# A change to a kernel

A Trainium2 kernel in raw Bass for eight cores. Each change is traced through the code before it is run; then its result is given, and at the end why.

## The inputs

From the reference program:

~~~python
D_MODEL = 2048
BATCH = 2
SEQ = 4096
DEPTH = 1
DEC_BATCH = 8
DEC_SEQ = 64
PAST_LEN = 4096
N_HEADS = 8
HEAD_DIM = 128
ATTN_W = N_HEADS * HEAD_DIM
CONV_CH = D_MODEL - ATTN_W
CONV_WIDTH = 3
IN_COLS = 3 * ATTN_W + 3 * CONV_CH
D_FF = ((8 * D_MODEL + 3 * 256 - 1) // (3 * 256)) * 256
QBLOCK = 128
EPS = 1e-6
def setup_inputs(seed: int = 0) -> dict:
    key = jax.random.key(seed)
    ks = jax.random.split(key, 20)
    f32 = jnp.float32
    nrm = lambda k, shape, s: jax.random.normal(k, shape, f32) * s
    return {
        "x_prompt": nrm(ks[0], (BATCH, SEQ, D_MODEL), 1.0),
        "x_sample": nrm(ks[1], (DEC_BATCH, DEC_SEQ, D_MODEL), 1.0),
        "cache_k": nrm(ks[2], (DEPTH, DEC_BATCH, PAST_LEN, N_HEADS, HEAD_DIM), 1.0),
        "cache_v": nrm(ks[3], (DEPTH, DEC_BATCH, PAST_LEN, N_HEADS, HEAD_DIM), 1.0),
        "state_conv": nrm(ks[4], (DEPTH, DEC_BATCH, CONV_WIDTH - 1, CONV_CH), 1.0),
        "g_norm1": 1.0 + nrm(ks[5], (DEPTH, D_MODEL), 0.01),
        "w_in": nrm(ks[6], (DEPTH, D_MODEL, IN_COLS), D_MODEL ** -0.5),
        "g_q": 1.0 + nrm(ks[7], (DEPTH, HEAD_DIM), 0.01),
        "g_k": 1.0 + nrm(ks[8], (DEPTH, HEAD_DIM), 0.01),
        "conv_w": nrm(ks[9], (DEPTH, CONV_WIDTH, CONV_CH), CONV_WIDTH ** -0.5),
        "g_attn_out": 1.0 + nrm(ks[10], (DEPTH, ATTN_W), 0.01),
        "g_conv_out": 1.0 + nrm(ks[11], (DEPTH, CONV_CH), 0.01),
        "w_out": nrm(ks[12], (DEPTH, D_MODEL, D_MODEL), D_MODEL ** -0.5),
        "g_norm2": 1.0 + nrm(ks[13], (DEPTH, D_MODEL), 0.01),
        "w_gate": nrm(ks[14], (DEPTH, D_MODEL, D_FF), D_MODEL ** -0.5),
        "w_up": nrm(ks[15], (DEPTH, D_MODEL, D_FF), D_MODEL ** -0.5),
        "w_down": nrm(ks[16], (DEPTH, D_FF, D_MODEL), D_FF ** -0.5),
    }
~~~

## The kernel

This version passes the check below. Parts that the changes do not touch are left out, as marked.

~~~python
import contextlib
import numpy as np
import ml_dtypes
import concourse.bass as bass
import concourse.mybir as mybir
from concourse.bass_utils import run_bass_kernel_spmd
F32 = mybir.dt.float32
BF = mybir.dt.bfloat16
AF = mybir.ActivationFunctionType
ALU = mybir.AluOpType
EPS = 1e-6
NEG = -30000.0
D = 2048
DFF = 5632
NOWN = 1088
NCV = 8 * 130 + 64
class Chain:
    def __init__(self, eng, sem):
        self.eng, self.sem, self.n = eng, sem, 0
    def step(self, ins):
        self.n += 1
        ins.then_inc(self.sem, 1)
    def settle(self):
        if self.n:
            self.eng.wait_ge(self.sem, self.n)
def build():
# ... lines 27 to 30 left out
    def dout(name, shape, dt=F32):
        d[name] = nc.dram_tensor(name, list(shape), dt, kind="ExternalOutput").ap()
    def dtmp(name, shape, dt):
        d[name] = nc.dram_tensor(name, list(shape), dt, kind="Internal").ap()
    din("x_ctx", [4096, D]); din("x_own", [1024, D]); din("x_smp", [64, D]); din("ck", [4096, 1024]); din("cv", [4096, 1024])
    din("w_in", [D, 6144]); din("w_out", [D, D]); din("w_gate", [D, DFF]); din("w_up", [D, DFF])
    din("w_down", [DFF, D])
    din("g1bc", [128, D]); din("g2bc", [128, D]); din("gqbc", [128, 128]); din("gkbc", [128, 128])
    din("gaT", [128, 8]); din("gcT", [128, 8]); din("cwT", [128, 24]); din("scT", [128, 16])
    din("ident", [128, 128], BF); din("negT", [128, 128], BF); din("negU", [128, 128], BF)
    din("maskp", [128, 256], BF); din("masks", [128, 1024], BF); din("onesb", [128, 1], BF)
    dout("y_p", [1024, D]); dout("y_s", [64, D]); dout("k_p", [1024, 1024]); dout("v_p", [1024, 1024])
    dout("k_s", [64, 1024]); dout("v_s", [64, 1024]); dout("conv_pT", [128, 16]); dout("conv_sT", [128, 16])
    dtmp("k_keep", [4096, 1024], BF); dtmp("v_keep", [8, 128, 16, 256], BF); dtmp("h_keep", [128, 16, NCV], BF)
    w_in_v = d["w_in"].rearrange("(kc p) n -> p kc n", p=128)
    with contextlib.ExitStack() as es:
        uid = [0]
        def sem(name, stack=None):
            uid[0] += 1
            return (stack or es).enter_context(nc.semaphore(f"{name}_{uid[0]}"))
        def sb(name, shape, dt, stack=None):
            uid[0] += 1
            return (stack or es).enter_context(nc.sbuf_tensor(f"{name}_{uid[0]}", list(shape), dt))
        def ps(name, shape, dt, stack):
            uid[0] += 1
            return stack.enter_context(nc.psum_tensor(f"{name}_{uid[0]}", list(shape), dt))
        identb = sb("identb", [128, 128], BF); negTb = sb("negTb", [128, 128], BF); negUb = sb("negUb", [128, 128], BF)
        maskpb = sb("maskpb", [128, 256], BF); masksb = sb("masksb", [128, 1024], BF); onesb = sb("onesbs", [128, 1], BF)
        gaT = sb("gaTs", [128, 8], F32); gcT = sb("gcTs", [128, 8], F32)
        cwT = sb("cwTs", [128, 24], F32); scT = sb("scTs", [128, 16], F32)
        gqs = sb("gqs", [128, 128], F32); gkb = sb("gkb", [128, 128], F32)
        ssq_a = sb("ssq_a", [128, 9], F32); ssq_c = sb("ssq_c", [128, 9], F32)
        ra = sb("ra", [128, 9], F32); rc = sb("rc", [128, 9], F32)
# ... lines 64 to 83 stand in the diff
            mixA, mixC = mix[:, 0:8, :], mix[:, 8:16, :]
            big = sb("big", [128, 12288], BF, esM)
            with contextlib.ExitStack() as esQ:
# ... lines 87 to 98 stand in the diff
            w.append(t[:, :, :].rearrange("p a b -> p (a b)")[:, 0:8192].rearrange("p (k n) -> p k n", n=512))
# ... lines 100 to 123 stand in the diff
        def rows(bi):
            return 64 if bi == SMP else 128
        def own(bi):
            return bi < SMP and (bi // 2) % 2 == 1
        def out_rows(bi):
            return (0, 64) if bi == SMP else (64, 128)
        def queries(bi):
# ... lines 131 to 157 stand in the diff
                out_no[bi] = n_o
# ... lines 159 to 164 stand in the diff
                def load_x(bi):
                    if bi >= 2:
                        sp.wait_ge(s_hn, bi - 1)
                    src = d["x_ctx"][bi * 128:(bi + 1) * 128, :] if bi < SMP else d["x_smp"][:, :]
                    sp.dma_start(out=xb[bi % 2][:rows(bi), :], in_=src).then_inc(s_x[bi % 2], 16)
                def store(bi):
                    i2 = bi % 2
# ... lines 172 to 178 stand in the diff
                        sp.wait_ge(s_v, v_of[bi])
                        sp.dma_start(out=vp[i, i2] if bi < SMP else d["v_s"][:, :], in_=v32[r0:r1, :]).then_inc(s_vo, 16)
                    if own(bi) and i2 == 1:
                        i = bi // 4
                        sp.wait_ge(s_hb, hb_of[bi])
                        sp.dma_start(out=d["h_keep"][:, :, i * 130:(i + 1) * 130], in_=hblk[i % 2][:, :, :]).then_inc(s_hs[i % 2], 16)
                    if bi < SMP and i2 == 1:
                        P = bi // 2
                        sp.wait_ge(s_v, v_of[bi])
# ... lines 188 to 228 stand in the diff
                pool.memset(vnew[:], 0.0).then_inc(s_z, 1)
# ... lines 230 to 241 stand in the diff
                def front(bi):
                    R = rows(bi)
# ... lines 244 to 250 stand in the diff
                    ch.settle()
# ... lines 252 to 262 stand in the diff
                    ch.settle()
                    act.activation(out=rk[i2][:R, o:o + 4], in_=lnk[i2][:R, o:o + 4], func=AF.Exp, scale=-0.5).then_inc(s_rk, 1)
                def values(bi, hf):
                    R = rows(bi)
                    i2 = bi % 2
                    P = bi // 2
                    use = use_of[bi, f"v{hf}"]
                    r0, r1 = out_rows(bi)
                    act.wait_ge(s_mm, use + 1)
# ... lines 272 to 310 stand in the diff
                def norm_x(bi):
                    R = rows(bi)
                    i2 = bi % 2
# ... lines 314 to 395 stand in the diff
        kTh = [sb(f"kTh{i}", [128, 4096], BF, es) for i in range(2)]
        Vh = [sb(f"Vh{i}", [128, 16, 256], BF, es) for i in range(2)]
        kst = [sb(f"kstc{i}", [128, 2, 1024], BF, es) for i in range(2)]
        hTo = sb("hTo", [128, 16, NCV], BF, es)
        flat = hTo[:, :, :].rearrange("p k t -> p (k t)")
        vst = [flat[:, i * 2048:(i + 1) * 2048].rearrange("p (m n) -> p m n", m=2) for i in range(5)]
        kTs = [flat[:, (5 + i) * 2048:(6 + i) * 2048].rearrange("p (a b) -> p a b", b=128) for i in range(2)]
        wc = [big[:, i * 6144:(i + 1) * 6144].rearrange("p (j k n) -> p j k n", j=3, n=128) for i in range(2)]
        c32 = sb("c32", [128, 390], F32, es)
        u32 = [sb(f"u32{i}", [128, 390], F32, es) for i in range(2)]
        t1 = sb("t1", [128, 384], F32, es)
        oc32 = [sb(f"oc32{i}", [128, 384], F32, es) for i in range(2)]
        osqc = sb("osqc", [128, 384], F32, es)
        cacc = sb("cacc", [128, NOWN], F32, es)
        cpT = sb("cpT", [128, 16], F32, es); csT = sb("csT", [128, 16], F32, es)
        ef = [sb(f"ef{i}", [128, 3, 512], BF, es) for i in range(4)]
        tt = [sb(f"tt{i}", [128, 512], BF, es) for i in range(2)]
        lg = [sb(f"lg{i}", [128, 512], BF, es) for i in range(2)]
        rr = [sb(f"rr{i}", [128, 512], BF, es) for i in range(2)]
        wt = [sb(f"wt{i}", [128, 2, 512], BF, es) for i in range(3)]
        o32 = [sb(f"o32{i}", [128, 512], F32, es) for i in range(2)]
        osq = sb("osq", [128, 512], F32, es)
        oacc = sb("oacc", [128, NOWN], F32, es)
        pS = [ps(f"pS{i}", [128, 2, 512], F32, es) for i in range(2)]
        pR = ps("pR", [128, 512], F32, es)
        pO = ps("pO", [128, 512], F32, es)
        pX = [ps(f"pX{i}", [128, 512], F32, es) for i in range(2)]
        pC = [t[:, :].bitcast(BF).rearrange("p (a b) -> p a b", b=128) for t in pX]
        units, seqs = [], []
        for h in range(8):
            for s in range(2):
                top = 8 * s + 7
                for P in range(top, -1, -1):
                    c0 = max(0, P // 2 - 4 * s) * 128
# ... lines 430 to 433 left out
        for P in range(16, -1, -1):
# ... lines 435 to 444 left out
        for it in range(first_smp - 6):
# ... lines 446 to 451 left out
        for it in range(first_smp):
# ... lines 453 to 457 left out
        s_kvl = [[sem("kva0"), sem("kva1")], [sem("kvb0"), sem("kvb1")]]
        s_ck = [sem("ck0"), sem("ck1")]; s_cv = [sem(f"cv{i}") for i in range(5)]
        s_C = sem("C"); s_kTs = [sem("kTsA"), sem("kTsD")]
        s_S = sem("S"); s_E = sem("E"); s_f = sem("f"); s_T = sem("T"); s_L = sem("L"); s_tri = sem("tri"); s_R = sem("R")
        s_w = sem("w"); s_O = sem("O"); s_oc = sem("oc"); s_mx = sem("mx"); s_sq = sem("sq"); s_sum = sem("sum")
        s_hi = sem("hi"); s_M = sem("M"); s_ps = sem("ps")
        s_h = [sem(f"hl{i}") for i in range(3)]; s_wc = [sem("wc0"), sem("wc1")]; s_G = sem("G"); s_c = sem("c32")
        s_u = sem("u"); s_co = sem("co"); s_csq = sem("csq"); s_csum = sem("csum"); s_cs = sem("cs")
        s_out = sem("cvo"); s_ds = sem("dsc")
        release = []
        for c in range(24):
            release += [(s_c, c + 1), (s_u, c + 1), (s_co, c + 1)]
        with nc.Block() as blk:
            @blk.sync
            def _(sp):
                for h in range(8):
                    b = h % 2
                    if h >= 2:
                        sp.wait_ge(s_O, last_of[2 * (h - 2) + 1] + 1)
                    for hf in range(2):
                        sp.dma_start_transpose(out=kTh[b][:, hf * 2048:(hf + 1) * 2048].unsqueeze(1),
                                               in_=d["k_keep"][hf * 2048:(hf + 1) * 2048, h * 128:(h + 1) * 128]
                                               ).then_inc(s_kvl[hf][b], 16)
                        sp.dma_start(out=Vh[b][:, hf * 8:(hf + 1) * 8, :],
                                     in_=d["v_keep"][h, :, hf * 8:(hf + 1) * 8, :]).then_inc(s_kvl[hf][b], 16)
                    if h == 0:
                        for ti, (T0, n) in enumerate(tiles):
                            sp.dma_start(out=hTo[:, :, T0:T0 + n], in_=d["h_keep"][:, :, T0:T0 + n]).then_inc(s_h[ti], 16)
                sp.wait_ge(s_cs, 16)
                sp.dma_start(out=d["conv_pT"][:, :], in_=cpT[:, :]).then_inc(s_out, 16)
                sp.dma_start(out=d["conv_sT"][:, :], in_=csT[:, :]).then_inc(s_out, 16)
                sp.wait_ge(s_out, 32)
            @blk.gpsimd
            def _(pool):
# ... lines 492 to 503 left out
                def load_w(g):
                    if g >= 2:
                        pool.wait_ge(s_G, 9 * (g - 1))
                    for j in order:
                        c0 = 3072 + 1024 * j + g * 128
                        pool.dma_start(out=wc[g % 2][:, j, :, :], in_=w_in_v[:, :, c0:c0 + 128]).then_inc(s_wc[g % 2], 16)
# ... lines 510 to 540 left out
                for it in range(NU + 3):
# ... lines 542 to 550 left out
                    if it == first_smp:
                        for c in range(5):
                            load_values(c)
                        pool.dma_start(out=big[:, 0:8192].rearrange("p (k n) -> p k n", n=512),
                                       in_=d["w_out"].rearrange("(kc p) n -> p kc n", p=128)[:, :, 0:512]).then_inc(s_wo[0], 16)
# ... lines 556 to 564 left out
            def _(pe):
# ... lines 566 to 617 left out
                def output(ui):
                    u = units[ui]; c0 = u['c0']; h = u['h']; P = u['P']; sq = u['seq']; w = wt[ui % 3]
                    pe.wait_ge(s_w, ui + 1)
# ... lines 621 to 642 left out
                def conv(count):
                    for _ in range(count):
                        k, kc = divmod(n_cv[0], 16)
# ... lines 646 to 649 left out
                        if kc == 0:
# ... lines 651 to 654 left out
                            if k >= 2:
                                pe.wait_ge(*release[k - 2])
# ... lines 657 to 684 left out
            def _(act):
                def move_cache(c):
# ... lines 687 to 689 left out
                    act.activation(out=kTs[c % 2][:, 0:8, :], in_=pC[0][:, :, :], func=AF.Copy).then_inc(s_kTs[0], 1)
                for it in range(NU + 4):
                    if it < NU:
                        u = units[it]; c0 = u['c0']
                        act.wait_ge(s_S, it + 1)
                        if it >= 4:
                            act.wait_ge(s_w, it - 3)
                        act.activation(out=ef[it % 4][:, 0:3:2, c0:512],
                                       in_=pS[it % 2][:, :, c0:512], func=AF.Exp).then_inc(s_E, 1)
                    if 0 <= it - 2 < NU:
                        ui = it - 2
                        c0 = units[ui]['c0']
                        act.wait_ge(s_tri, ui + 1)
                        if ui >= 2:
                            act.wait_ge(s_w, ui - 1)
                        act.activation(out=rr[ui % 2][:, c0:512], in_=pR[:, c0:512], func=AF.Exp).then_inc(s_R, 1)
                    if 0 <= it - 1 < NU:
                        ui = it - 1
                        c0 = units[ui]['c0']
                        act.wait_ge(s_T, ui + 1)
                        act.activation(out=lg[ui % 2][:, c0:512], in_=tt[ui % 2][:, c0:512], func=AF.Ln, bias=1.0).then_inc(s_L, 1)
# ... lines 711 to 716 left out
                    for c in range(24):
# ... lines 718 to 723 left out
                        if done[3 * c] == it:
# ... lines 725 to 728 left out
                            act.activation(out=c32[:, :n], in_=pX[(3 * c) % 2][:, :n], func=AF.Copy).then_inc(s_c, 1)
# ... lines 730 to 732 left out
            def _(dve):
                ch = Chain(dve, s_ds)
# ... lines 735 to 745 left out
                def conv_u(c):
                    g, ti = work[c]
                    u, ph = u32[c % 2], pX[(3 * c + 1) % 2]
                    dve.wait_ge(s_c, c + 1)
# ... lines 750 to 752 left out
                    if ti < 2:
                        dve.tensor_tensor(out=u[:, :390], in0=ph[:, :390], in1=c32[:, :390], op=ALU.mult).then_inc(s_u, 1)
# ... lines 755 to 769 left out
                def conv_gate(c):
                    g, ti = work[c]
                    o, pb = oc32[c % 2], pX[(3 * c + 2) % 2]
                    T = blocks_of(c)[0][1]
# ... lines 774 to 785 left out
                for it in range(NU + 4):
                    if it < NU:
                        c0 = units[it]['c0']
# ... lines 789 to 796 left out
                    if 0 <= it - 2 < NU:
                        ui = it - 2
                        c0 = units[ui]['c0']
# ... lines 800 to 851 left out
def stage_tail(nc, d, sb, ps, sem, tr, mix, big, s_wo, ssq_a, ssq_c, lna, lnc, ra, rc):
# ... lines 853 to 856 left out
    with contextlib.ExitStack() as es:
# ... lines 858 to 860 left out
        hn = sb("hnc", [128, D], BF, es)
# ... lines 862 to 864 left out
        rs = [sb(f"rsc{i}", [128, 1], F32, es) for i in range(2)]
# ... lines 866 to 881 left out
        pT = [(as_blocks(pGt[1]), as_blocks(pUt[1]))] * 7 + [(as_blocks(pD[i][:, :]), as_blocks(pD[i + 2][:, :])) for i in range(2)]
# ... lines 883 to 888 left out
        s_rs = sem("rsc"); s_hn = sem("hnc"); s_pT = sem("pTc"); s_hA = sem("hA"); s_hD = sem("hD")
# ... lines 890 to 899 left out
        steps = []
# ... lines 901 to 907 left out
        with nc.Block() as blk:
            @blk.sync
            def _(sp):
                for hf in range(2):
                    cols = slice(hf * 1024, (hf + 1) * 1024)
                    for m, R in mblocks:
                        src = d["x_own"][m * 128:(m + 1) * 128, cols] if m < 8 else d["x_smp"][:, cols]
                        sp.dma_start(out=x1[:R, m, cols], in_=src).then_inc(s_x0[hf][m], 16)
                    if hf == 0:
                        sp.dma_start(out=gb[:], in_=d["g2bc"][:, :]).then_inc(s_g, 16)
                sp.wait_ge(s_hn, 9)
                sp.dma_start(out=x1[64:128, 8, 0:1024], in_=x1[0:64, 8, 1024:2048]).then_inc(s_fold, 16)
                for m in range(8):
                    sp.wait_ge(s_x, (NG - 1) * NDN + 4 * m + 4)
                    sp.dma_start(out=d["y_p"][m * 128:(m + 1) * 128, :], in_=x1[:, m, :]).then_inc(s_y, 16)
                sp.wait_ge(s_x, NG * NDN)
                for hf in range(2):
                    sp.dma_start(out=d["y_s"][:, hf * 1024:(hf + 1) * 1024], in_=x1[hf * 64:hf * 64 + 64, 8, 0:1024]).then_inc(s_y, 16)
                sp.wait_ge(s_y, 160)
            @blk.gpsimd
            def _(pool):
                def load_w(G):
                    wi = G % 2
                    if G >= 2:
                        pool.wait_ge(s_up, (G - 1) * NGU)
                    if G == 1:
                        pool.wait_ge(s_C, NO)
                    pool.dma_start(out=wg[wi][:, :, :], in_=wgv[:, :, G * GW:(G + 1) * GW]).then_inc(s_wg[wi], 16)
                    pool.dma_start(out=wu[wi][:, :, :], in_=wuv[:, :, G * GW:(G + 1) * GW]).then_inc(s_wu[wi], 16)
                def load_wd(G):
                    wi = G % 2
                    if G == 0:
                        pool.wait_ge(s_C, NO)
                    if G >= 2:
                        pool.wait_ge(s_dn, (G - 1) * NDN)
                    pool.dma_start(out=wd[wi][:, :, :], in_=wdv[:, 2 * G:2 * G + 2, :]).then_inc(s_wd[wi], 16)
                pool.memset(ssq_a[64:128, 8:9], 1.0).then_inc(s_one, 1)
                pool.memset(ssq_c[64:128, 8:9], 1.0).then_inc(s_one, 1)
                for nn in range(1, 4):
                    pool.dma_start(out=wo[nn], in_=w_out_v[:, :, nn * 512:(nn + 1) * 512]).then_inc(s_wo[nn], 16)
                load_w(0)
                load_wd(0)
                for G in range(NG):
                    if G + 1 < NG:
                        load_w(G + 1)
                        load_wd(G + 1)
            @blk.tensor
            def _(pe):
                def project(c):
                    m, nn = out[c]
                    R = mblocks[m][1]
                    b = c % 2
                    if m == 0:
                        pe.wait_ge(s_wo[nn], 16)
                    if c >= 2:
                        pe.wait_ge(s_fA, c - 1)
                    for kc in range(8):
                        ins = pe.matmul(pA[b][:R, :], lhsT=mix[:, kc, m * 128:m * 128 + R], rhs=wo[nn][:, kc, :],
                                        start=kc == 0, stop=kc == 7)
                    ins.then_inc(s_A, 1)
                    if c >= 2:
                        pe.wait_ge(s_fC, c - 1)
                    for kc in range(8, 16):
                        ins = pe.matmul(pC[b][:R, :], lhsT=mix[:, kc, m * 128:m * 128 + R], rhs=wo[nn][:, kc, :],
                                        start=kc == 8, stop=kc == 15)
                    ins.then_inc(s_C, 1)
# ... lines 974 to 985 left out
                def gate(G, i, c):
                    f, T0, n = gu[i]
                    b = c % 2
                    wi = G % 2
# ... lines 990 to 1001 left out
                def up(G, i, c):
                    f, T0, n = gu[i]
                    b = c % 2
                    wi = G % 2
# ... lines 1006 to 1016 left out
                for kind, G, i, c in steps:
                    wi = G % 2
# ... lines 1019 to 1023 left out
                    else:
# ... lines 1025 to 1031 left out
                        for f in range(2):
# ... lines 1033 to 1035 left out
                            else:
                                for hf in range(2):
                                    c0 = hf * 1024 + nn * 512
# ... lines 1039 to 1042 left out
            def _(act):
                ch = Chain(act, s_as)
# ... lines 1045 to 1078 left out
            def _(dve):
# ... lines 1080 to 1114 left out
                for kind, G, i, c in steps:
                    wi = G % 2
# ... lines 1117 to 1134 left out
def _consts():
# ... lines 1136 to 1138 left out
    ident = np.eye(128, dtype=np.float32).astype(bf)
    negT = np.where(k >= q, -1.0, 0.0).astype(np.float32).astype(bf)
    negU = np.where(k < q, -1.0, 0.0).astype(np.float32).astype(bf)
    maskp = np.concatenate([np.where(2 * k + m >= 128 + q, NEG, 0.0) for m in range(2)], axis=1).astype(np.float32)
    q64 = np.arange(64)[None, :]
    ms = np.where((k >= q64) | (k >= 64), NEG, 0.0).astype(np.float32)
    masks = np.concatenate([np.tile(ms, (1, 8)), np.full((128, 512), NEG, np.float32)], axis=1)
    return dict(ident=ident, negT=negT, negU=negU, maskp=maskp.astype(bf), masks=masks.astype(bf),
                onesb=np.ones((128, 1), np.float32).astype(bf))
def kernel(x_prompt, x_sample, cache_k, cache_v, state_conv, g_norm1, w_in, g_q, g_k, conv_w,
# ... lines 1149 to 1155 left out
    shared = dict(
# ... lines 1157 to 1159 left out
        gqbc=np.ascontiguousarray(np.broadcast_to(f(g_q)[0][None, :], (128, 128))),
        gkbc=np.ascontiguousarray(np.broadcast_to(f(g_k)[0][None, :], (128, 128))),
        gaT=np.ascontiguousarray(f(g_attn_out)[0].reshape(8, 128).T),
        gcT=np.ascontiguousarray(f(g_conv_out)[0].reshape(8, 128).T),
        cwT=np.ascontiguousarray(f(conv_w)[0].reshape(3, 8, 128).transpose(2, 1, 0).reshape(128, 24)),
# ... lines 1165 to 1177 left out
    R = res.results
# ... lines 1179 to 1193 left out
~~~

## The check

Each version is built for the chip and then run in the instruction-level simulator with its race detector on. The run must end, and the outputs must be finite and agree with the reference within bounds. A version can fail by a data race, a semaphore race, a deadlock, NaN or inf, wrong values, a read of memory that it has not written, or a refusal by the build. The simulator fills memory that was never written with NaN and refuses most reads of bytes that still belong to an earlier tile. The race detector takes semaphore waits and drains, with what follows from them, as order. Queue order serves between TensorE's matmuls and transposes, except in the row-tile case below; on another engine it does not order a compute instruction's write after an earlier compute instruction's read, whatever the distance. It also counts as data races, when nothing orders them, two engines on one PSUM bank and 32-partition quadrant, reads included; two matmuls from different row tiles of one tiling mode into one bank and quadrant; and two Pool instructions in which different Q7 cores both read or both write the same 16 partitions, the cores being counted from each operand's start partition. A wait on an engine's compute instruction covers its earlier compute instructions. Most reads of SBUF or PSUM bytes last written under another tensor's name are refused, padding included.

## Change 1, to the kernel above

~~~diff
--- before.py
+++ after.py
@@ -64,20 +64,8 @@
         lna = sb("lna", [128, 9], F32); lnc = sb("lnc", [128, 9], F32)
         def tr(pe, out, in_):
             return pe.transpose(out=out, in_=in_, identity=identb[:in_.shape[0], :in_.shape[0]])
-        s_c = sem("c0")
-        consts = (("ident", identb), ("negT", negTb), ("negU", negUb), ("maskp", maskpb), ("masks", masksb),
-                  ("onesb", onesb), ("gaT", gaT), ("gcT", gcT), ("cwT", cwT), ("scT", scT),
-                  ("gqbc", gqs), ("gkbc", gkb))
-        with nc.Block() as blk:
-            @blk.sync
-            def _(sp):
-                for nm, t in consts:
-                    sp.dma_start(out=t[:], in_=d[nm][:, :]).then_inc(s_c, 16)
-                sp.wait_ge(s_c, 16 * len(consts))
-            @blk.vector
-            def _(dve):
-                dve.wait_ge(s_c, 16 * len(consts))
-                dve.tensor_scalar(out=gqs[:], in0=gqs[:], scalar1=float(128.0 ** -0.5), scalar2=None, op0=ALU.mult)
+        consts = (("negT", negTb), ("negU", negUb), ("maskp", maskpb), ("masks", masksb), ("onesb", onesb), ("gaT", gaT),
+                  ("gcT", gcT), ("cwT", cwT), ("scT", scT))
         s_wo = [sem(f"wo{i}") for i in range(4)]
         with contextlib.ExitStack() as esM:
             mix = sb("mix", [128, 16, NOWN], BF, esM)
@@ -87,12 +75,12 @@
                 qT = sb("qTc", [128, 8, NOWN], BF, esQ)
                 knew = sb("knew", [128, 8, 128], BF, esQ)
                 vnew = sb("vnew", [128, 1024], BF, esQ)
-                stage_a(nc, d, sb, ps, sem, tr, w_in_v, mixA, mixC, big, qT, knew, vnew, gqs, gkb)
+                stage_a(nc, d, sb, ps, sem, tr, w_in_v, mixA, mixC, big, qT, knew, vnew, gqs, gkb, identb, consts)
                 stage_mix(nc, d, sb, ps, sem, tr, w_in_v, qT, knew, vnew, identb, negTb, negUb, maskpb, masksb, onesb, gaT,
                           mixA, ssq_a, mixC, cwT, scT, gcT, ssq_c, big, s_wo)
             stage_tail(nc, d, sb, ps, sem, tr, mix, big, s_wo, ssq_a, ssq_c, lna, lnc, ra, rc)
     return nc
-def stage_a(nc, d, sb, ps, sem, tr, w_in_v, spare0, spare1, big, qT, knew, vnew, gqs, gkb):
+def stage_a(nc, d, sb, ps, sem, tr, w_in_v, spare0, spare1, big, qT, knew, vnew, gqs, gkb, identb, consts):
     with contextlib.ExitStack() as es:
         w = [big[:, 0:8192].rearrange("p (k n) -> p k n", n=512)] + [sb(f"wA{i}", [128, 16, 512], BF, es) for i in range(1, 4)]
         for t in (spare0, spare1):
@@ -100,24 +88,24 @@
         g1b = big[:, 8192:12288].bitcast(F32)
         xb = [sb(f"xb{i}", [128, D], F32, es) for i in range(2)]
         hn = [sb(f"hn{i}", [128, D], BF, es) for i in range(2)]
-        hnT = [sb(f"hnT{i}", [128, 16, 128], BF, es) for i in range(2)]
+        hnT = [sb(f"hnT{i}", [128, 16, 128], BF, es) for i in range(3)]
         hblk = [sb(f"hblk{i}", [128, 16, 130], BF, es) for i in range(2)]
         ss = [sb(f"ss{i}", [128, 1], F32, es) for i in range(2)]
         lnv = [sb(f"lnv{i}", [128, 1], F32, es) for i in range(2)]
         rs = [sb(f"rs{i}", [128, 1], F32, es) for i in range(2)]
-        ssk = [sb(f"ssk{i}", [128, 16], F32, es) for i in range(2)]
-        lnk = [sb(f"lnk{i}", [128, 16], F32, es) for i in range(2)]
-        rk = [sb(f"rk{i}", [128, 16], F32, es) for i in range(2)]
+        ssk = [sb(f"ssk{i}", [128, 16], F32, es) for i in range(3)]
+        lnk = [sb(f"lnk{i}", [128, 16], F32, es) for i in range(3)]
+        rk = [sb(f"rk{i}", [128, 16], F32, es) for i in range(3)]
         k32 = sb("k32", [128, 1024], F32, es); v32 = sb("v32", [128, 1024], F32, es)
-        kbf = [sb(f"kbf{i}", [128, 1024], BF, es) for i in range(2)]
+        kbf = [sb(f"kbf{i}", [128, 1024], BF, es) for i in range(3)]
         qbf = sb("qbf", [128, 1024], BF, es)
         junk = sb("junk", [128, 512], BF, es)
         vst = [sb(f"vst{i}", [128, 8, 2, 128], BF, es) for i in range(2)]
-        pKV = [ps(f"pKV{i}", [128, 512], F32, es) for i in range(4)]
-        pKT = ps("pKT", [128, 8, 128], BF, es)
-        pQT = ps("pQT", [128, 8, 128], BF, es)
+        pT = ps("pT", [128, 16, 128], BF, es)
+        pKV = [ps(f"pKV{i}", [128, 512], F32, es) for i in range(6)]
         NB = 33
         SMP = 32
+        WAVE = 3
         vd = d["v_keep"].rearrange("h p b c -> p h b c")
         kp = d["k_p"].rearrange("(i p m) n -> i m p n", p=64, m=2)
         vp = d["v_p"].rearrange("(i p m) n -> i m p n", p=64, m=2)
@@ -131,27 +119,32 @@
             return bi == SMP or (own(bi) and bi % 2 == 1)
         s_g = sem("g1"); s_w = [sem(f"w{i}") for i in range(6)]
         s_x = [sem("xa"), sem("xb")]
-        s_rs = sem("rs"); s_hn = sem("hn"); s_t = [sem("t0"), sem("t1")]; s_hb = sem("hb")
+        s_id = sem("id"); s_gq = sem("gq"); s_gs = sem("gs"); s_cn = sem("cn")
+        s_rs = sem("rs"); s_hn = sem("hn"); s_pT = sem("pT"); s_hT = sem("hT"); s_t = [sem(f"t{i}") for i in range(3)]; s_hb = sem("hb")
         s_mm = sem("mm"); s_rk = sem("rk"); s_kn = sem("kn"); s_v = sem("v"); s_z = sem("znew")
-        s_trk = sem("trk"); s_trq = sem("trq"); s_kT = sem("kT"); s_qT = sem("qT")
+        s_kT = sem("kT"); s_qT = sem("qT")
         s_ko = sem("ko"); s_vo = sem("vo")
-        s_ks = [sem("ks0"), sem("ks1")]; s_vs = [sem("vs0"), sem("vs1")]; s_hs = [sem("hs0"), sem("hs1")]
+        s_ks = [sem(f"ks{i}") for i in range(3)]; s_vs = [sem("vs0"), sem("vs1")]; s_hs = [sem("hs0"), sem("hs1")]
         s_as = sem("as")
         use_of, release = {}, []
         kn_of, v_of, mm_of, q_of, out_no, hb_of = {}, {}, {}, {}, {}, {}
         n_kn = n_v = n_q = n_o = n_hb = 0
+        kinds = ("k0", "k1", "v0", "v1")
+        steps = [(bi, kind) for kind in kinds for bi in range(WAVE)]
+        for bi in range(WAVE, NB):
+            steps += [(bi, kind) for kind in kinds + (("q0", "q1") if queries(bi) else ())]
+        for bi, kind in steps:
+            use_of[bi, kind] = len(release)
+            if kind[0] == "v":
+                n_v += 1
+                release.append((s_v, n_v))
+                v_of[bi] = n_v
+            else:
+                n_kn += 1
+                kn_of[bi, kind] = n_kn
+                release.append((s_kn, n_kn))
+            mm_of[bi] = len(release)
         for bi in range(NB):
-            for kind in ("k0", "k1", "v0", "v1") + (("q0", "q1") if queries(bi) else ()):
-                use_of[bi, kind] = len(release)
-                if kind[0] == "v":
-                    n_v += 1
-                    release.append((s_v, n_v))
-                else:
-                    n_kn += 1
-                    kn_of[bi, kind] = n_kn
-                    release.append((s_kn, n_kn))
-            v_of[bi] = n_v
-            mm_of[bi] = len(release)
             q_of[bi] = n_q
             n_q += queries(bi)
             if own(bi) or bi == SMP:
@@ -159,6 +152,19 @@
                 n_o += 1
             n_hb += own(bi)
             hb_of[bi] = n_hb
+        next_x = {(bi, "k0"): bi + 2 for bi in range(WAVE, NB - 2)}
+        next_x[0, "k1"] = 3
+        next_x[0, "v0"] = 4
+        def turned(eng, bi):
+            if bi < WAVE:
+                eng.wait_ge(s_hT, bi + 1)
+            else:
+                eng.wait_ge(s_t[bi % 3], 16 * (bi // 3))
+        def read(eng, bi):
+            if bi < WAVE:
+                eng.wait_ge(s_pT, bi + 1)
+            else:
+                eng.wait_ge(s_t[bi % 3], 16 * (bi // 3))
         with nc.Block() as blk:
             @blk.sync
             def _(sp):
@@ -172,7 +178,10 @@
                     r0, r1 = out_rows(bi)
                     sp.wait_ge(s_kn, kn_of[bi, "k1"])
                     if bi < SMP:
-                        sp.dma_start(out=d["k_keep"][bi * 128:(bi + 1) * 128, :], in_=kbf[i2][:, :]).then_inc(s_ks[i2], 16)
+                        sp.dma_start(out=d["k_keep"][bi * 128:(bi + 1) * 128, :], in_=kbf[bi % 3][:, :]).then_inc(s_ks[bi % 3], 16)
+                    else:
+                        sp.wait_ge(s_z, 1)
+                        sp.dma_start_transpose(out=knew[:, :, :64], in_=kbf[bi % 3][:64, :]).then_inc(s_kT, 16)
                     if bi in out_no:
                         i = bi // 4
                         sp.dma_start(out=kp[i, i2] if bi < SMP else d["k_s"][:, :], in_=k32[r0:r1, :]).then_inc(s_ko, 16)
@@ -188,41 +197,56 @@
                         sp.dma_start(out=vd[:, :, P, :], in_=vst[P % 2][:, :, :, :].rearrange("p h m c -> p h (m c)")
                                      ).then_inc(s_vs[P % 2], 16)
                     if bi == SMP:
-                        sp.wait_ge(s_t[i2], 16 * (bi // 2 + 1))
-                        sp.dma_start(out=d["h_keep"][:, :, 1040:NCV], in_=hnT[i2][:, :, :64]).then_inc(s_hs[0], 16)
+                        turned(sp, bi)
+                        sp.dma_start(out=d["h_keep"][:, :, 1040:NCV], in_=hnT[bi % 3][:, :, :64]).then_inc(s_hs[0], 16)
+                    if queries(bi):
+                        c0 = (bi // 4) * 128
+                        sp.wait_ge(s_kn, kn_of[bi, "q1"])
+                        sp.dma_start_transpose(out=qT[:, :, c0:c0 + rows(bi)], in_=qbf[:rows(bi), :]).then_inc(s_qT, 16)
                 def turn(bi):
                     R = rows(bi)
-                    i2 = bi % 2
                     sp.wait_ge(s_hn, bi + 1)
-                    if bi >= 2:
-                        sp.wait_ge(s_mm, mm_of[bi - 2])
-                        if own(bi - 2):
-                            sp.wait_ge(s_hb, hb_of[bi - 2])
-                    sp.dma_start_transpose(out=hnT[i2][:, :, :R], in_=hn[i2][:R, :]).then_inc(s_t[i2], 16)
+                    sp.wait_ge(s_mm, mm_of[bi - 3])
+                    if own(bi - 3):
+                        sp.wait_ge(s_hb, hb_of[bi - 3])
+                    sp.dma_start_transpose(out=hnT[bi % 3][:, :, :R], in_=hn[bi % 2][:R, :]).then_inc(s_t[bi % 3], 16)
+                load_x(0)
+                sp.dma_start(out=identb[:, :], in_=d["ident"][:, :]).then_inc(s_id, 16)
                 sp.dma_start(out=g1b[:, :], in_=d["g1bc"][:, :]).then_inc(s_g, 16)
-                load_x(0)
                 load_x(1)
-                turn(0)
+                sp.dma_start(out=gqs[:, :], in_=d["gqbc"][:, :]).then_inc(s_gq, 16)
+                sp.dma_start(out=gkb[:, :], in_=d["gkbc"][:, :]).then_inc(s_gq, 16)
                 load_x(2)
-                for bi in range(NB + 1):
+                load_x(3)
+                load_x(4)
+                for nm, t in consts:
+                    sp.dma_start(out=t[:], in_=d[nm][:, :]).then_inc(s_cn, 16)
+                turn(3)
+                load_x(5)
+                store(0)
+                store(1)
+                for bi in range(WAVE, NB + 1):
                     if bi + 1 < NB:
                         turn(bi + 1)
                     if bi + 3 < NB:
                         load_x(bi + 3)
-                    if bi >= 1:
-                        store(bi - 1)
+                    store(bi - 1)
+                sp.wait_ge(s_cn, 16 * len(consts))
+                sp.wait_ge(s_kT, 16)
+                sp.wait_ge(s_qT, 16 * n_q)
+                for i in range(3):
+                    sp.wait_ge(s_ks[i], 16 * (11 if i < 2 else 10))
                 sp.wait_ge(s_ko, 16 * n_o)
                 sp.wait_ge(s_vo, 16 * n_o)
                 for i2 in range(2):
-                    sp.wait_ge(s_ks[i2], 16 * 16)
                     sp.wait_ge(s_vs[i2], 16 * 8)
                     sp.wait_ge(s_hs[i2], 16 * (5 if i2 == 0 else 4))
             @blk.gpsimd
             def _(pool):
                 for i, c0 in enumerate((1024, 1536, 2048, 2560, 0, 512)):
-                    if i >= 2:
-                        pool.wait_ge(s_w[i - 2], 32)
                     for half in range(2):
+                        if i >= 1:
+                            pool.wait_ge(s_w[i - 1], 16 * (half + 1))
                         pool.dma_start(out=w[i][:, half * 8:(half + 1) * 8, :],
                                        in_=w_in_v[:, half * 8:(half + 1) * 8, c0:c0 + 512]).then_inc(s_w[i], 16)
                 pool.memset(knew[:], 0.0).then_inc(s_z, 1)
@@ -230,12 +254,12 @@
                 for bi in range(SMP):
                     if own(bi):
                         i, m = bi // 4, bi % 2
-                        pool.wait_ge(s_t[m], 16 * (bi // 2 + 1))
+                        turned(pool, bi)
                         if m == 0 and i >= 2:
                             pool.wait_ge(s_hs[i % 2], 16 * (i // 2))
                             pool.wait_ge(s_mm, mm_of[bi - 7])
                         pool.tensor_copy(out=hblk[i % 2][:, :, :].rearrange("p k (t m) -> p k t m", m=2)[:, :, :, m],
-                                         in_=hnT[m][:, :, 63:128]).then_inc(s_hb, 1)
+                                         in_=hnT[bi % 3][:, :, 63:128]).then_inc(s_hb, 1)
             @blk.scalar
             def _(act):
                 ch = Chain(act, s_as)
@@ -244,7 +268,7 @@
                     i2 = bi % 2
                     act.wait_ge(s_x[i2], 16 * (bi // 2 + 1))
                     if bi >= 2:
-                        act.wait_ge(s_t[i2], 16 * (bi // 2))
+                        read(act, bi - 2)
                     ch.step(act.activation(out=hn[i2][:R, :], in_=xb[i2][:R, :], func=AF.Square, accum_out=ss[i2][:R, :]))
                     ch.settle()
                     ch.step(act.activation(out=lnv[i2][:R, :], in_=ss[i2][:R, :], func=AF.Ln, scale=1.0 / D, bias=EPS))
@@ -252,11 +276,13 @@
                     act.activation(out=rs[i2][:R, :], in_=lnv[i2][:R, :], func=AF.Exp, scale=-0.5).then_inc(s_rs, 1)
                 def head_rstd(bi, kind, o):
                     R = rows(bi)
-                    i2 = bi % 2
+                    i2 = bi % 3
                     use = use_of[bi, kind]
+                    if kind == "k0" and bi >= 3:
+                        act.wait_ge(s_kn, kn_of[bi - 3, "q1" if queries(bi - 3) else "k1"])
                     act.wait_ge(s_mm, use + 1)
                     for h in range(4):
-                        ch.step(act.activation(out=junk[:R, h * 128:(h + 1) * 128], in_=pKV[use % 4][:R, h * 128:(h + 1) * 128],
+                        ch.step(act.activation(out=junk[:R, h * 128:(h + 1) * 128], in_=pKV[use % 6][:R, h * 128:(h + 1) * 128],
                                                func=AF.Square, accum_out=ssk[i2][:R, o + h:o + h + 1]))
                     ch.settle()
                     ch.step(act.activation(out=lnk[i2][:R, o:o + 4], in_=ssk[i2][:R, o:o + 4], func=AF.Ln, scale=1.0 / 128, bias=EPS))
@@ -272,39 +298,26 @@
                     if bi in out_no:
                         if out_no[bi] and hf == 0:
                             act.wait_ge(s_vo, 16 * out_no[bi])
-                        act.activation(out=v32[r0:r1, hf * 512:(hf + 1) * 512], in_=pKV[use % 4][r0:r1, :], func=AF.Copy)
+                        act.activation(out=v32[r0:r1, hf * 512:(hf + 1) * 512], in_=pKV[use % 6][r0:r1, :], func=AF.Copy)
                     if bi == SMP:
                         act.wait_ge(s_z, 2)
-                        act.activation(out=vnew[:R, hf * 512:(hf + 1) * 512], in_=pKV[use % 4][:R, :], func=AF.Copy).then_inc(s_v, 1)
+                        act.activation(out=vnew[:R, hf * 512:(hf + 1) * 512], in_=pKV[use % 6][:R, :], func=AF.Copy).then_inc(s_v, 1)
                     else:
                         if P >= 2 and i2 == 0 and hf == 0:
                             act.wait_ge(s_vs[P % 2], 16 * (P // 2))
                         act.activation(out=vst[P % 2][:, hf * 4:(hf + 1) * 4, i2, :],
-                                       in_=pKV[use % 4][:, :].rearrange("p (h c) -> p h c", c=128), func=AF.Copy).then_inc(s_v, 1)
+                                       in_=pKV[use % 6][:, :].rearrange("p (h c) -> p h c", c=128), func=AF.Copy).then_inc(s_v, 1)
+                at = {"k0": 0, "k1": 4, "q0": 8, "q1": 12}
                 front(0)
                 front(1)
-                for bi in range(NB):
-                    R = rows(bi)
-                    i2 = bi % 2
-                    P = bi // 2
-                    if bi >= 2:
-                        act.wait_ge(s_kn, kn_of[bi - 2, "q1" if queries(bi - 2) else "k1"])
-                    head_rstd(bi, "k0", 0)
-                    if bi + 2 < NB:
-                        front(bi + 2)
-                    head_rstd(bi, "k1", 4)
-                    values(bi, 0)
-                    values(bi, 1)
-                    if queries(bi):
-                        head_rstd(bi, "q0", 8)
-                        head_rstd(bi, "q1", 12)
-                    if bi == SMP:
-                        act.wait_ge(s_trk, 1)
-                        act.activation(out=knew[:, :, :R], in_=pKT[:, :, :R], func=AF.Copy).then_inc(s_kT, 1)
-                    if queries(bi):
-                        c0 = (bi // 4) * 128
-                        act.wait_ge(s_trq, q_of[bi] + 1)
-                        act.activation(out=qT[:, :, c0:c0 + R], in_=pQT[:, :, :R], func=AF.Copy).then_inc(s_qT, 1)
+                front(2)
+                for bi, kind in steps:
+                    if kind[0] == "v":
+                        values(bi, int(kind[1]))
+                    else:
+                        head_rstd(bi, kind, at[kind])
+                    if (bi, kind) in next_x:
+                        front(next_x[bi, kind])
             @blk.vector
             def _(dve):
                 n_rk = [0]
@@ -314,82 +327,87 @@
                     dve.wait_ge(s_rs, bi + 1)
                     dve.scalar_tensor_tensor(out=hn[i2][:R, :], in0=xb[i2][:R, :], scalar=rs[i2][:R, :], in1=g1b[:R, :],
                                              op0=ALU.mult, op1=ALU.mult).then_inc(s_hn, 1)
-                def norm_half(bi, kind, o, dst, hf, r0, r1, g):
-                    i2 = bi % 2
-                    use = use_of[bi, kind]
+                def move_hT(bi):
+                    dve.wait_ge(s_pT, bi + 1)
+                    dve.tensor_copy(out=hnT[bi][:, :, :], in_=pT[:, :, :]).then_inc(s_hT, 1)
+                def norm_half(bi, use, o, dst, hf, r0, r1, g):
                     for h in range(4):
                         c = hf * 512 + h * 128
-                        ins = dve.scalar_tensor_tensor(out=dst[r0:r1, c:c + 128], in0=pKV[use % 4][r0:r1, h * 128:(h + 1) * 128],
-                                                       scalar=rk[i2][r0:r1, o + h:o + h + 1], in1=g[r0:r1, :],
+                        ins = dve.scalar_tensor_tensor(out=dst[r0:r1, c:c + 128], in0=pKV[use % 6][r0:r1, h * 128:(h + 1) * 128],
+                                                       scalar=rk[bi % 3][r0:r1, o + h:o + h + 1], in1=g[r0:r1, :],
                                                        op0=ALU.mult, op1=ALU.mult)
                     return ins
                 def keys(bi, hf):
-                    i2 = bi % 2
+                    use = use_of[bi, f"k{hf}"]
                     n_rk[0] += 1
                     dve.wait_ge(s_rk, n_rk[0])
-                    if bi >= 2 and hf == 0:
-                        dve.wait_ge(s_ks[i2], 16 * (bi // 2))
-                    ins = norm_half(bi, f"k{hf}", 4 * hf, kbf[i2], hf, 0, rows(bi), gkb)
+                    if bi >= 3 and hf == 0:
+                        dve.wait_ge(s_ks[bi % 3], 16 * (bi // 3))
+                    ins = norm_half(bi, use, 4 * hf, kbf[bi % 3], hf, 0, rows(bi), gkb)
                     if bi in out_no:
                         if out_no[bi] and hf == 0:
                             dve.wait_ge(s_ko, 16 * out_no[bi])
-                        ins = norm_half(bi, f"k{hf}", 4 * hf, k32, hf, *out_rows(bi), gkb)
+                        ins = norm_half(bi, use, 4 * hf, k32, hf, *out_rows(bi), gkb)
                     ins.then_inc(s_kn, 1)
+                def scale_queries(bi, hf):
+                    n_rk[0] += 1
+                    dve.wait_ge(s_rk, n_rk[0])
+                    if q_of[bi] >= 1 and hf == 0:
+                        dve.wait_ge(s_qT, 16 * q_of[bi])
+                    norm_half(bi, use_of[bi, f"q{hf}"], 8 + 4 * hf, qbf, hf, 0, rows(bi), gqs).then_inc(s_kn, 1)
                 dve.wait_ge(s_g, 16)
                 norm_x(0)
+                move_hT(0)
                 norm_x(1)
-                for bi in range(NB):
-                    keys(bi, 0)
-                    if bi + 2 < NB:
-                        norm_x(bi + 2)
-                    keys(bi, 1)
-                    if queries(bi):
-                        for hf in range(2):
-                            n_rk[0] += 1
-                            dve.wait_ge(s_rk, n_rk[0])
-                            if q_of[bi] >= 1 and hf == 0:
-                                dve.wait_ge(s_trq, q_of[bi])
-                            norm_half(bi, f"q{hf}", 8 + 4 * hf, qbf, hf, 0, rows(bi), gqs).then_inc(s_kn, 1)
+                move_hT(1)
+                norm_x(2)
+                dve.wait_ge(s_gq, 32)
+                dve.tensor_scalar(out=gqs[:], in0=gqs[:], scalar1=float(128.0 ** -0.5), scalar2=None, op0=ALU.mult).then_inc(s_gs, 1)
+                dve.wait_ge(s_gs, 1)
+                move_hT(2)
+                for bi, kind in steps:
+                    if kind[0] == "k":
+                        keys(bi, int(kind[1]))
+                    elif kind[0] == "q":
+                        scale_queries(bi, int(kind[1]))
+                    if (bi, kind) in next_x:
+                        norm_x(next_x[bi, kind])
             @blk.tensor
             def _(pe):
-                def project(bi, kind, wi, lhs):
+                def transpose_x(bi):
+                    pe.wait_ge(s_hn, bi + 1)
+                    if bi == 0:
+                        pe.wait_ge(s_id, 16)
+                    else:
+                        pe.wait_ge(s_hT, bi)
+                    for kc in range(16):
+                        ins = tr(pe, pT[:, kc, :], hn[bi % 2][:, kc * 128:(kc + 1) * 128])
+                    ins.then_inc(s_pT, 1)
+                def project(bi, kind):
                     R = rows(bi)
                     use = use_of[bi, kind]
+                    wi = ("k0", "k1", "v0", "v1", "q0", "q1").index(kind)
+                    if kind == "k0":
+                        turned(pe, bi)
                     if bi == 0 or kind[0] == "q" and q_of[bi] == 0:
                         pe.wait_ge(s_w[wi], 32)
-                    if use >= 4:
-                        pe.wait_ge(*release[use - 4])
+                    if kind == "q0" and bi != SMP:
+                        pe.wait_ge(s_hb, hb_of[bi])
+                    if use >= 6:
+                        pe.wait_ge(*release[use - 6])
                     for kc in range(16):
-                        ins = pe.matmul(pKV[use % 4][:R, :], lhsT=lhs(kc), rhs=w[wi][:, kc, :], start=kc == 0, stop=kc == 15)
+                        if kind[0] == "q" and bi != SMP:
+                            lhsT = hblk[(bi // 4) % 2][:, kc, 2:130]
+                        else:
+                            lhsT = hnT[bi % 3][:, kc, :R]
+                        ins = pe.matmul(pKV[use % 6][:R, :], lhsT=lhsT, rhs=w[wi][:, kc, :], start=kc == 0, stop=kc == 15)
                     ins.then_inc(s_mm, 1)
-                for bi in range(NB):
-                    R = rows(bi)
-                    i2 = bi % 2
-                    pe.wait_ge(s_t[i2], 16 * (bi // 2 + 1))
-                    project(bi, "k0", 0, lambda kc: hnT[i2][:, kc, :R])
-                    project(bi, "k1", 1, lambda kc: hnT[i2][:, kc, :R])
-                    project(bi, "v0", 2, lambda kc: hnT[i2][:, kc, :R])
-                    project(bi, "v1", 3, lambda kc: hnT[i2][:, kc, :R])
-                    if bi == SMP:
-                        project(bi, "q0", 4, lambda kc: hnT[i2][:, kc, :R])
-                        project(bi, "q1", 5, lambda kc: hnT[i2][:, kc, :R])
-                    elif queries(bi):
-                        hb = hblk[(bi // 4) % 2]
-                        pe.wait_ge(s_hb, hb_of[bi])
-                        project(bi, "q0", 4, lambda kc: hb[:, kc, 2:130])
-                        project(bi, "q1", 5, lambda kc: hb[:, kc, 2:130])
-                    if bi == SMP:
-                        pe.wait_ge(s_kn, kn_of[bi, "k1"])
-                        for h in range(8):
-                            ins = tr(pe, pKT[:, h, :R], kbf[i2][:R, h * 128:(h + 1) * 128])
-                        ins.then_inc(s_trk, 1)
-                    if queries(bi):
-                        pe.wait_ge(s_kn, kn_of[bi, "q1"])
-                        if q_of[bi] >= 1:
-                            pe.wait_ge(s_qT, q_of[bi])
-                        for h in range(8):
-                            ins = tr(pe, pQT[:, h, :R], qbf[:R, h * 128:(h + 1) * 128])
-                        ins.then_inc(s_trq, 1)
+                transpose_x(0)
+                transpose_x(1)
+                for bi, kind in steps:
+                    if (bi, kind) == (2, "k0"):
+                        transpose_x(2)
+                    project(bi, kind)
 def stage_mix(nc, d, sb, ps, sem, tr, w_in_v, qT, knew, vnew, identb, negTb, negUb, maskpb, masksb, onesb, gaT,
               mixA, ssq_a, mixC, cwT, scT, gcT, ssq_c, big, s_wo):
     with contextlib.ExitStack() as es:
~~~

### Trace

1. Hunks in order.
 - The constants block goes: `consts` moves into `stage_a`, counted on `s_cn`. `identb` goes on `s_id`, `gqs` and `gkb` on `s_gq`, and the scaling on `s_gs`.
 - `hnT`, `ssk`, `lnk`, `rk` and `kbf` go from two to three copies. PSUM becomes `pT` plus six `pKV`.
 - A `steps` list runs blocks 0..2 kind by kind, then each block alone.
 - `turned` and `read` choose `s_hT`/`s_pT` or `s_t[bi % 3]`.
 - Sync: DMA transposes now fill `knew` and `qT`; the start and final waits change.
 - Pool: weight loads wait on `s_w[i - 1]`; `hblk` reads `hnT[bi % 3]`.
 - Scalar, Vector and Tensor follow `steps`; PE transposes feed blocks 0..2.

2. Space. `pT` is 16*128*2 = 4096 B, two banks; six `pKV` at 2048 B take six. Eight banks are used and each 256 B transpose stays inside one. SBUF, main tensors in bytes: constants about 4.8K, `mix` 34816, `big` 24576, `qT` 17408, `knew`+`vnew` 4096, three `wA` 49152, `xb` 16384, `hn` 8192, `hnT` 12288, `hblk` 8320, `k32`+`v32` 8192, `kbf` 6144, `qbf` 2048, `junk` 1024, `vst` 8192. That is about 206.3K of the about 212,800 B which the Trainium skill's SBUF page leaves usable, over 5 KiB clear.

3. Removed constants block: who now waits for each constant?
 - PE waits `s_id` 16 before its first `tr`.
 - Vector waits `s_gq` 32 and then `s_gs` 1 before any `keys` or `scale_queries`.
 - The remaining ten are used in the next stage; sync waits 16*10 on `s_cn` before its block ends.
 - `g1b` is waited by `s_g` 16. All are covered.

4. Wave start: does it hang? `front(0)`, `norm_x(0)` give `s_hn` 1; `transpose_x(0)` gives `s_pT` 1; `move_hT(0)` gives `s_hT` 1. `transpose_x(1)` waits `s_hn` 2 and `s_hT` 1. `front(2)` overwrites `hn[0]` after `s_pT` 1. `transpose_x(2)` comes after `(1, "k0")`, which needs only w[0] and `s_hT` 2. Vector's `move_hT(2)` stands before all `keys`, but the PE uses only banks 0 and 1 before it. No cycle.

5. Wave to steady state. Uses are k0: 0..2, k1: 3..5, v0: 6..8, v1: 9..11, so `mm_of[0]` = 10. Use 9 waits `release[3]`, which is `(0, "k1")` and needs no store. `norm_x(3)` follows `(0, "k1")` and `norm_x(4)` follows `(0, "v0")`; `load_x(3)` and `load_x(4)` need `s_hn` 2 and 3. `turn(3)` waits `s_hn` 4 and `s_mm` 10, then `s_t[0]` = 16 = 16*(3//3). `turn(5)` waits `s_mm` 12 and `hb_of[2]` = 1, so `hnT[2]` is free of the Pool read. Closed.

6. Middle trip. Sync at loop 7 does `turn(8)`, `load_x(10)`, `store(6)`. `turn(8)` needs `s_hn` 9 from `norm_x(8)` after `(6, "k0")`, which needs `s_ks[0]` 32 from `store(3)` and `s_ko` 32, also `store(3)`, issued at loop 4. Then `keys(7, 0)` waits `s_ko` 48 from `store(6)`. `scale_queries(7, 0)` waits `s_qT` 16 from `store(3)`. The order moves on.

7. Last block. `turned(.., 32)` wants 160 on `s_t[2]`: blocks 5, 8, ..., 32 are ten. `keys(32, 0)` wants `s_ks[2]` 160: blocks 2, ..., 29 are ten. Final 11, 11, 10 agree. `n_q` is 9, so `s_qT` ends at 144. `knew` is zeroed under `s_z` 1 before its transposing DMA.

8. DMA transposes. The destinations are SBUF, the dtype is 2-byte, and the rows are 128 or 64. `qT` pitch is 2176 = 68*32 B and `c0` steps 256 B, so alignment holds. All issue from sync, one stream, so the skill's two-stream corruption does not arise.

9. Statistics and PSUM reuse. `rk[bi % 3]` is rewritten after `s_kn` for block `bi - 3`. `pKV[use % 6]` is refilled after `release[use - 6]`, and the Scalar read precedes the Vector read through `s_rk`. `hblk` refill waits `mm_of[bi - 7]`, the query block of `i - 2`. Ordered.

10. Pool weight loads. The new lines are `if i >= 1:` and `pool.wait_ge(s_w[i - 1], 16 * (half + 1))`, before the two DMAs per `i`, both `.then_inc(s_w[i], 16)`. Run:
 - i=0 issues half 0 and half 1 with no wait between them; both count on `s_w[0]`.
 - i=1, half 0 waits `s_w[0]` >= 16 while both of those DMAs may be in flight.
 - i=1, half 1 waits `s_w[0]` >= 32, which is whole.
 - i=2, half 0 waits `s_w[1]` >= 16. Half 1 of w[1] was issued straight before; half 0 of w[1] has never been waited for.

 Question: does 16 name half 0 alone? The Trainium skill's DMA page says each of 16 engines posts its own +1 and that two DMAs in flight sharing one semaphore can fill each other's count; the same queue gives no completion order. So 16 can be met by half 1, or by a mix. The old wait was `s_w[i - 2]` at 32, the whole sum of both.

11. Does the loose wait matter to data? The DMA it gates writes `w[i]`, another buffer, and PE waits the full 32 before reading any `w[wi]`. So no data race follows; the wait only paces the loads. It is nevertheless a wait that different increments can meet, present at i = 1..5 on every schedule. Neighbouring code keeps such counts apart: `s_x0[hf][m]` is one semaphore per DMA, and `s_x`, `s_vs`, `s_t` are split so that only one DMA is outstanding per count.

12. Other shared counts: `s_gq` at 32 and `s_cn` at 160 are full sums. `s_ks`, `s_ko`, `s_vo` and `s_qT` each have the next DMA issued only after the previous one was waited. None repeats step 10.

13. Weighing. Values, space and progress hold along the printed lines. The one flaw met is the wait for 16 on `s_w[i - 1]` with two 16s outstanding, reached almost at the start. The expectation is a semaphore race, with a pass left only if the detector orders two DMAs of the Pool queue.

Verdict before the run: it fails with a semaphore race (chance of passing: 30 in 100).

### Result

The version failed with a semaphore race.

~~~text
SemaphoreRace: Pool (I-429) waits for semaphore $105 w0_72 >= 16, which can be met by Pool (I-427) (incremented it to 16) and also by Pool (I-428) (incremented it to 32): on hardware the wait may pass after either.
~~~

## Trying a fix

Step 10 found it: I-427 and I-428 are the two halves of w[0], both on w0_72, and the wait for 16 belongs to i=1. A repair must give each half its own count, one DMA outstanding on it; step 13 found no second such place.

~~~diff
--- before.py
+++ after.py
@@ -118,5 +118,5 @@
         def queries(bi):
             return bi == SMP or (own(bi) and bi % 2 == 1)
-        s_g = sem("g1"); s_w = [sem(f"w{i}") for i in range(6)]
+        s_g = sem("g1"); s_w = [sem(f"w{i}") for i in range(2)]
         s_x = [sem("xa"), sem("xb")]
         s_id = sem("id"); s_gq = sem("gq"); s_gs = sem("gs"); s_cn = sem("cn")
@@ -247,7 +247,7 @@
                     for half in range(2):
                         if i >= 1:
-                            pool.wait_ge(s_w[i - 1], 16 * (half + 1))
+                            pool.wait_ge(s_w[half], 16 * i)
                         pool.dma_start(out=w[i][:, half * 8:(half + 1) * 8, :],
-                                       in_=w_in_v[:, half * 8:(half + 1) * 8, c0:c0 + 512]).then_inc(s_w[i], 16)
+                                       in_=w_in_v[:, half * 8:(half + 1) * 8, c0:c0 + 512]).then_inc(s_w[half], 16)
                 pool.memset(knew[:], 0.0).then_inc(s_z, 1)
                 pool.memset(vnew[:], 0.0).then_inc(s_z, 1)
@@ -391,5 +391,6 @@
                         turned(pe, bi)
                     if bi == 0 or kind[0] == "q" and q_of[bi] == 0:
-                        pe.wait_ge(s_w[wi], 32)
+                        for half in range(2):
+                            pe.wait_ge(s_w[half], 16 * (wi + 1))
                     if kind == "q0" and bi != SMP:
                         pe.wait_ge(s_hb, hb_of[bi])
~~~

Each half of w[i] is issued only after s_w[half] reaches 16*i, so one DMA is outstanding per semaphore. The PE's 16*(wi + 1) on both counts names exactly the loads 0..wi; later increments follow the counted ones through the Pool wait. The totals are 96 each, and four semaphores fewer are used. The remaining risk is a fault elsewhere in this large change that the first message hid, which keeps the estimate short of certain. Chance of passing: 79 in 100.

The patched version passed the check.

The run confirms that the shared count was the only fault the check met; the patched version was not run on a chip. It cures the fault: each half's next load waits for that half's previous one, so every count has one source. The finer pacing stays. What goes is the chance of a first half starting once the other half alone has landed. The three hunks were tested together only. The try says that a repair must give each half its own count; that is too strict, since a wait for the full 32 on `s_w[i - 1]` would also be met only by both halves, at the price of the pacing by halves.

## Why change 1 failed

The rule is in the message, and the Trainium skill's DMA page gives the same one: each engine posts its own +1, and two DMAs in flight on one semaphore can fill each other's count. Before the change the loop waited for `s_w[i - 2]` at 32, the sum of both halves, which no partial landing could meet.

By the code the chip's data would not suffer. The ambiguous wait only paces DMAs into another buffer, the next wait demands the full 32, and the tensor engine waits `pe.wait_ge(s_w[wi], 32)` before reading. Not run on a chip.

The trace in hindsight. The verdict was right. Step 10 decided it, and step 11 rightly found that data stays safe. Step 3 is false in "The remaining ten" and "16*10": `consts` holds nine entries (negT, negU, maskp, masks, onesb, gaT, gcT, cwT, scT), so sync waits 16*9 = 144. Step 12 repeats it in "`s_cn` at 160"; it is 144, still the full sum. The result settles step 13's doubt whether the detector orders two DMAs of the Pool queue for this count: it does not. The trace named no second fault, and the patched version's pass showed none.

To carry over. When a change makes a wait ask for a partial count on a semaphore, check whether two DMAs that increment it can be in flight together; if so, the partial count names neither of them, even when both were issued on one queue.
